# A change to a kernel

A Trainium2 kernel in Tile for eight cores. Each change is traced through the code before it is run; then its result is given, and at the end why.

## The inputs

From the reference program:

~~~python
D_MODEL = 2048
BATCH = 1
SEQ = 256
DEPTH = 1
HEAD_DIM = 128
GDN_HEADS = 8
MOBA_HEADS = 8
GDN_WIDTH = GDN_HEADS * HEAD_DIM
MOBA_WIDTH = MOBA_HEADS * HEAD_DIM
MIX_WIDTH = GDN_WIDTH + MOBA_WIDTH
CONV_WIDTH = 4
GDN_CHUNK = 64
MOBA_BLOCK = 256
MOBA_TOPK = 3
MOBA_Q_CHUNK = 32
N_GROUPS = 4
EXPERTS_PER_GROUP = 8
N_EXPERTS = N_GROUPS * EXPERTS_PER_GROUP
TOPK_IN_GROUP = 2
D_EXPERT = 512
EXPERT_ROW_BLOCK = 128
RMS_EPS = 1e-6
NEG_INF = -1e30
IN_SPLITS = (GDN_WIDTH, GDN_WIDTH, GDN_WIDTH, GDN_WIDTH, GDN_HEADS, GDN_HEADS, MOBA_WIDTH, MOBA_WIDTH, MOBA_WIDTH)
IN_PROJ_WIDTH = 4 * GDN_WIDTH + 2 * GDN_HEADS + 3 * MOBA_WIDTH
kernel_name = 'hybrid_gdn_moba_hier_moe_block'
~~~

The reference program's inputs, by name, type and shape, before any split over the cores:

~~~text
x: bfloat16 [1, 256, 2048]
norm_mix_w: bfloat16 [1, 2048]
w_in: bfloat16 [1, 2048, 7184]
gdn_conv_w: bfloat16 [1, 4, 3072]
gdn_A_log: bfloat16 [1, 8]
gdn_dt_bias: bfloat16 [1, 8]
gdn_out_norm_w: bfloat16 [1, 128]
moba_out_norm_w: bfloat16 [1, 128]
w_out: bfloat16 [1, 2048, 2048]
norm_ffn_w: bfloat16 [1, 2048]
w_router_group: bfloat16 [1, 2048, 4]
b_router_group: bfloat16 [1, 4]
w_router_expert: bfloat16 [1, 2048, 32]
b_router_expert: bfloat16 [1, 32]
w_expert_gate: bfloat16 [1, 32, 2048, 512]
w_expert_up: bfloat16 [1, 32, 2048, 512]
w_expert_down: bfloat16 [1, 32, 512, 2048]
norm_final_w: bfloat16 [2048]
~~~

## The kernel

This version passes the check below. Parts that the changes do not touch are left out, as marked.

~~~python
import numpy as np
import concourse.bass as bass
import concourse.tile as tile
from concourse import mybir
BF = mybir.dt.bfloat16
F32 = mybir.dt.float32
AL = mybir.AluOpType
AF = mybir.ActivationFunctionType
AX = mybir.AxisListType
W8 = ("core_a", "core_b", "hbm")
EPS = 1e-6
SYNC = mybir.DependencyInfo(mybir.DependencyClass.Sync, mybir.DependencyReason.DATA)
GROUPS = [list(range(8))]
def input_shard_spec():
    return {
        "w_out": (None, None, ("core_b", "hbm")),
        "gdn_A_log": (None, W8),
        "gdn_dt_bias": (None, W8),
        "w_router_group": (None, ("core_b", "hbm"), None),
        "w_router_expert": (None, ("core_b", "hbm"), None),
        "w_expert_gate": (None, W8, None, None),
        "w_expert_up": (None, W8, None, None),
        "w_expert_down": (None, W8, None, None),
    }
def kernel(tc, ins, outs):
    nc = tc.nc
    V, A, G, T, S = nc.vector, nc.scalar, nc.gpsimd, nc.tensor, nc.sync
# ... lines 28 to 38 left out
    with ExitStack() as es:
        const = es.enter_context(tc.sbuf_pool(name="const", bufs=1))
        W = es.enter_context(tc.sbuf_pool(name="wexp", bufs=1))
        SLOT = 16384
        lay = {"off": 4 * SLOT}
        def wtile(shape, nm, nbytes):
            t_ = W.tile([128] + shape, BF, name=nm, offset=lay["off"])
            lay["off"] += nbytes
            assert lay["off"] <= 8 * SLOT
            return t_
        def slot_tile(i):
            return W.tile([128, 16, 512], BF, name=f"wsl{i}", offset=(i % 8) * SLOT)
        ps = es.enter_context(tc.psum_pool(name="ps", bufs=2))
        def pt(tag, bufs, dt=F32):
            n = 512 if dt == F32 else 1024
            return ps.tile([128, n], dt, name="ps_" + tag, tag=tag, bufs=bufs)
        pa = lambda dt=F32: pt("a", 2, dt)
        pb = lambda dt=F32: pt("b", 2, dt)
        pc = lambda dt=F32: pt("c", 4, dt)
        esA = ExitStack()
        big = esA.enter_context(tc.sbuf_pool(name="bigA", bufs=1))
        A.preload_act_table_set("natural_log_exp_and_others")
        idf = const.tile([128, 128], F32, name="idf")
        G.memset(idf[:], 1.0)
        G.affine_select(out=idf[:], in_=idf[:], compare_op=AL.is_equal, fill=0.0, base=0, pattern=[[-1, 128]], channel_multiplier=1)
        idb = const.tile([128, 128], BF, name="idb")
        G.tensor_copy(idb[:], idf[:])
        ones = const.tile([128, 128], F32, name="ones")
        V.memset(ones[:], 1.0)
        epsc = const.tile([128, 1], F32, name="epsc")
        V.memset(epsc[:], EPS)
        lnsc = const.tile([128, 1], F32, name="lnsc")
        V.memset(lnsc[:], float(-0.5 * np.log(128.0)))
        SL4, SL5, SL6, SL7 = 4 * SLOT, 5 * SLOT, 6 * SLOT, 7 * SLOT
        def wat(shape, nm, off, dt=BF):
            return W.tile([128] + shape, dt, name=nm, offset=off)
        xr = [wat([2048], f"xr{t}", SL6 + 4096 * t) for t in range(2)]
        for t in range(2):
            S.dma_start(out=xr[t][:], in_=ins["x"][0, t * 128:(t + 1) * 128, :])
        wn = const.tile([128, 16], BF, name="wn")
        A.dma_start(out=wn[:], in_=ins["norm_mix_w"][0, :].rearrange("(p k) -> p k", k=16))
        cw = const.tile([12, 128], BF, name="cw")
        A.dma_start(out=cw[:], in_=ins["gdn_conv_w"][0, :, :].rearrange("j (s c) -> (j s) c", s=3)[:, bass.ds(pid * 128, 128)])
        alog = const.tile([128, 1], BF, name="alog")
        A.dma_start(out=alog[:], in_=ins["gdn_A_log"][0:1, 0:1].broadcast_to([128, 1]))
        dtb = const.tile([128, 1], BF, name="dtb")
        A.dma_start(out=dtb[:], in_=ins["gdn_dt_bias"][0:1, 0:1].broadcast_to([128, 1]))
        offs = {"k": 1024, "q": 0, "v": 2048, "z": 3072, "mq": 4112, "mk": 5136, "mv": 6160}
        place = {"k": SL6 + 8192, "q": SL6 + 12288, "mv": SL6, "z": SL6 + 4096, "v": SL4, "mq": SL4 + 8192, "mk": SL4 + 12288}
        wsec = {}
        def load_sec(s):
            wsec[s] = wat([16, 128], "w_" + s, place[s])
            S.dma_start(
                out=wsec[s][:],
                in_=ins["w_in"][0, :, bass.ds(pid * 128 + offs[s], 128)].rearrange("(p k) c -> p k c", k=16))
        load_sec("k")
        wab = wat([16, 16], "wab", SL4 + 4096)
        S.dma_start(out=wab[:], in_=ins["w_in"][0, :, 4096:4112].rearrange("(p k) c -> p k c", k=16))
        for s in ("q", "mq", "mk", "v"):
            load_sec(s)
        ctab = const.tile([128, 1], F32, name="ctab")
        G.dma_start(out=ctab[:], in_=tab_d[bass.ds(pid, 1), :, :].rearrange("o p c -> (o p) c"))
        gw = const.tile([128, 1], BF, name="gw")
        G.dma_start(out=gw[:], in_=ins["gdn_out_norm_w"][0, :].rearrange("(p o) -> p o", o=1))
        mw = const.tile([128, 1], BF, name="mw")
        G.dma_start(out=mw[:], in_=ins["moba_out_norm_w"][0, :].rearrange("(p o) -> p o", o=1))
        nfr = const.tile([128, 512], BF, name="nfr")
        G.dma_start(out=nfr[:], in_=ins["norm_ffn_w"][0:1, bass.ds((pid % 4) * 512, 512)].broadcast_to([128, 512]))
        nfo = const.tile([128, 4], BF, name="nfo")
        G.dma_start(out=nfo[:], in_=ins["norm_ffn_w"][0, bass.ds((pid % 4) * 512, 512)].rearrange("(k p) -> p k", k=4))
        wrb = const.tile([128, 4, 36], BF, name="wrb")
        G.dma_start(out=wrb[:, :, 0:4], in_=ins["w_router_group"][0, :, :].rearrange("(k p) g -> p k g", k=4))
        G.dma_start(out=wrb[:, :, 4:36], in_=ins["w_router_expert"][0, :, :].rearrange("(k p) g -> p k g", k=4))
        brb = const.tile([128, 36], BF, name="brb")
        G.dma_start(out=brb[:, 0:4], in_=ins["b_router_group"][0:1, :].broadcast_to([128, 4]))
        G.dma_start(out=brb[:, 4:36], in_=ins["b_router_expert"][0:1, :].broadcast_to([128, 32]))
        wt = {}
        nload = [0]
        gates = {}
        def gate(d_):
            nload[0] += 1
            if nload[0] in gates:
                tc.add_manual_dep(d_.ins, gates[nload[0]].name, SYNC, reason="send first")
        def load_w(nm, e):
            t_ = slot_tile(len(wt))
            src = ins["w_expert_" + ("gate" if nm == "g" else "up")]
            for h in range(2):
                d_ = S.dma_start(out=t_[:, 8 * h:8 * h + 8, :],
                            in_=src[0, e, :, :].rearrange("(p k) c -> p k c", k=16)[:, 8 * h:8 * h + 8, :])
                gate(d_)
            wt[nm, e] = t_
        def load_d(q):
            t_ = slot_tile(len(wt))
            for e in range(4):
                S.dma_start(out=t_[:, 4 * e:4 * e + 4, :],
                            in_=ins["w_expert_down"][0, e, :, 512 * q:512 * q + 512].rearrange("(k p) c -> p k c", p=128))
            wt["d", q] = t_
        UO = const.tile([128, 256], F32, name="UO")
        G.memset(UO[:], 1.0)
        G.affine_select(out=UO[:, 0:128], in_=UO[:, 0:128], compare_op=AL.is_ge, fill=0.0, base=0, pattern=[[1, 128]], channel_multiplier=-1)
        SU = const.tile([128, 128], F32, name="SU")
        G.tensor_tensor(SU[:], UO[:, 0:128], idf[:], AL.subtract)
        SUb = const.tile([128, 128], BF, name="SUb")
        G.tensor_copy(SUb[:], SU[:])
        onesb = const.tile([128, 128], BF, name="onesb")
        G.memset(onesb[:], 1.0)
        def same_block(nm, b):
            m = big.tile([128, 128], F32, name=nm)
            n = 128 // b
            G.memset(m[:], 1.0)
            m3 = m[:].rearrange("p (n b) -> p n b", b=b)
            G.affine_select(out=m3, in_=m3, compare_op=AL.is_ge, fill=0.0, base=0, pattern=[[-b, n], [0, b]], channel_multiplier=1)
            G.affine_select(out=m3, in_=m3, compare_op=AL.is_ge, fill=0.0, base=b - 1, pattern=[[b, n], [0, b]], channel_multiplier=-1)
            return m
# ... lines 153 to 155 left out
        d64 = big.tile([128, 128], F32, name="d64")
# ... lines 157 to 161 left out
        M1 = big.tile([128, 384], F32, name="M1")
# ... lines 163 to 165 left out
        M2 = big.tile([128, 128], F32, name="M2")
        G.tensor_scalar(M2[:], m16[:], -1e30, 1e30, AL.mult, AL.add)
        G.affine_select(out=M2[:], in_=M2[:], compare_op=AL.is_gt, fill=1e30, base=0, pattern=[[-1, 128]], channel_multiplier=1)
        blk4 = const.tile([128, 128], F32, name="blk4")
# ... lines 170 to 173 left out
        iota64 = const.tile([128, 64], F32, name="iota64")
        G.iota(iota64[:], [[1, 64]], base=1, channel_multiplier=0, allow_small_or_imprecise_dtypes=True)
        alb = big.tile([128, 384], F32, name="alb")
        G.iota(alb[:, 0:128], [[-1, 128]], base=0, channel_multiplier=1, allow_small_or_imprecise_dtypes=True)
        G.iota(alb[:, 128:384], [[-1, 256]], base=128, channel_multiplier=1, allow_small_or_imprecise_dtypes=True)
        G.tensor_scalar(alb[:], alb[:], ctab[:, 0:1], None, AL.mult)
        G.affine_select(out=alb[:, 0:128], in_=alb[:, 0:128], compare_op=AL.is_ge, fill=-1e30, base=0, pattern=[[-1, 128]], channel_multiplier=1)
        G.affine_select(out=alb[:, 128:384], in_=alb[:, 128:384], compare_op=AL.is_ge, fill=-1e30, base=128, pattern=[[-1, 256]], channel_multiplier=1)
        wnf = const.tile([128, 16], F32, name="wnf")
        V.tensor_copy(wnf[:], wn[:])
        late = tc.keep_in_program_order
        def rsq(out, in_, scale, bias=None, extra=None):
            A.activation(out, in_, AF.Ln, bias=epsc[:, 0:1], scale=scale)
            if extra is None:
                A.activation(out, out, AF.Exp, scale=-0.5)
            else:
                A.activation(out, out, AF.Exp, scale=-0.5, bias=extra)
        mix = {nm: const.tile([128, 8, 2, 128], BF, name="mix" + nm) for nm in ("g", "m")}
        Lall = const.tile([128, 8, 37], F32, name="Lall")
        Xall = const.tile([128, 2, 2048], BF, name="Xall", tag="Xall")
        ssx = const.tile([128, 3], F32, name="ssx")
# ... lines 195 to 197 left out
        rstd = const.tile([128, 2], F32, name="rstd")
# ... lines 199 to 201 left out
        for g in range(4):
            p_ = pa(BF) if g < 2 else pc(BF)
            p3 = p_[:].rearrange("p (k t) -> p k t", k=4)
            for kk in range(4):
                for t in range(2):
                    T.transpose(p3[:, kk, t * 128:(t + 1) * 128], xr[t][:, g * 4 + kk::16], idb[:])
            xps.append(p3)
        V.tensor_tensor_reduce(junkA[:, 0:1024], xr[1][:, 0:1024], xr[1][:, 0:1024], 1.0, 0.0, AL.mult, AL.add, ssx[:, 1:2])
        korder = [g * 4 + kk for g0 in (0, 2) for kk in range(4) for g in (g0, g0 + 1)]
        for k in korder:
            src = xps[k // 4][:, k % 4, :]
            A.activation(xhi[:, k, :], src, AF.Identity, scale=wnf[:, k:k + 1])
            V.scalar_tensor_tensor(xlo[:, k, :], src, wnf[:, k:k + 1], xhi[:, k, :], AL.mult, AL.subtract)
        late(A.activation(junkA[:, 1024:2048], xr[1][:, 1024:2048], AF.Square, accum_out=ssx[:, 2:3]))
        V.tensor_tensor(ssx[:, 1:2], ssx[:, 1:2], ssx[:, 2:3], AL.add)
        rsq(rstd[:], ssx[:, 0:2], 1.0 / 2048)
        for s in ("mv", "z"):
            load_sec(s)
        xown = const.tile([128, 512], BF, name="xown")
        S.dma_start(out=xown[:], in_=ins["x"][0, :, :].rearrange("(p h) (q n) -> h q p n", h=2, q=4)[bass.ds(pid // 4, 1), bass.ds(pid % 4, 1), :, :].rearrange("h q p n -> (h q p) n"))
        wout = wat([16, 512], "wout", SL7)
        S.dma_start(out=wout[:], in_=ins["w_out"][0, :, :].rearrange("(k p) c -> p k c", p=128))
        permf = big.tile([128, 263], F32, name="permf")
        S.dma_start(out=permf[:], in_=perm_d[:, :])
        nfin = const.tile([128, 512], BF, name="nfin")
        S.dma_start(out=nfin[:], in_=ins["norm_final_w"][:].rearrange("(o q n) -> o q n", o=1, q=4).broadcast_to([32, 4, 512]))
        p_ = pa(BF)
        T.transpose(p_[:, 0:12], cw[:], idb[0:12, 0:12])
        cwf = const.tile([128, 12], F32, name="cwf")
        V.tensor_copy(cwf[:], p_[:, 0:12])
        def bcast_rows(dst_ps, col2, lhs_tmp_name):
            for t in range(2):
                b_ = big.tile([128, 128], F32, name=lhs_tmp_name, tag="bc", bufs=2)
                V.tensor_scalar(b_[:], ones[:], col2[:, t:t + 1], None, AL.mult)
                T.matmul(dst_ps[:, t * 128:(t + 1) * 128], b_[:], idf[:], start=True, stop=True)
        p_ = pc()
        bcast_rows(p_, rstd, "rb")
        rbc = big.tile([128, 256], F32, name="rbc")
        V.tensor_copy(rbc[:], p_[:, 0:256])
        dtbf = const.tile([128, 1], F32, name="dtbf")
        late(V.tensor_copy(dtbf[:], dtb[:]))
        negA = const.tile([128, 1], F32, name="negA")
        late(A.activation(negA[:], alog[:], AF.Exp))
        def proj_T(sec):
            p_ = pb()
            for j, xx in enumerate((xhi, xlo)):
                for i, k in enumerate(korder):
                    T.matmul(p_[:, 0:256], wsec[sec][:, k, :], xx[:, k, :], start=(i == 0 and j == 0), stop=(i == 15 and j == 1))
            return p_
        def proj_N(w, n):
            p_ = pb()
            for t in range(2):
                for j, xx in enumerate((xhi, xlo)):
                    for i, k in enumerate(korder):
                        T.matmul(p_[:, t * n:(t + 1) * n], xx[:, k, t * 128:(t + 1) * 128], w[:, k, :],
                                 start=(i == 0 and j == 0), stop=(i == 15 and j == 1))
            return p_[:, 0:2 * n].rearrange("p (t n) -> p t n", t=2)
        xpad = wat([3, 259], "xpad", SL4 + 4608, F32)
        V.memset(xpad[:, :, 0:3], 0.0)
        sil = big.tile([128, 3, 256], F32, name="sil")
        def sigm(out, in_):
            A.activation(out, in_, AF.Exp, scale=-1.0)
            A.activation(out, out, AF.Ln, bias=ones[:, 0:1])
            A.activation(out, out, AF.Exp, scale=-1.0)
        sidx = {"q": 0, "k": 1, "v": 2}
        nrm = {}
        def conv_sec(s):
            i = sidx[s]
            p_ = proj_T(s)
            V.tensor_tensor(xpad[:, i, 3:259], p_[:, 0:256], rbc[:], AL.mult)
            y = big.tile([128, 256], F32, name="ycv", tag="ycv", bufs=2)
            sg_ = big.tile([128, 256], F32, name="sgm", tag="sgm", bufs=2)
            V.tensor_scalar(y[:], xpad[:, i, 0:256], cwf[:, i:i + 1], None, AL.mult)
            for j in range(1, 4):
                V.scalar_tensor_tensor(y[:], xpad[:, i, j:j + 256], cwf[:, 3 * j + i:3 * j + i + 1], y[:], AL.mult, AL.add)
            V.tensor_scalar(y[:], y[:], -40.0, None, AL.max)
            sigm(sg_[:], y[:])
            V.tensor_tensor(sil[:, i, :], y[:], sg_[:], AL.mult)
        def l2n(s):
            i = sidx[s]
            sq = big.tile([128, 256], F32, name="sq", tag="sq", bufs=1)
            A.activation(sq[:], sil[:, i, :], AF.Square)
            p_ = pc()
            T.matmul(p_[:, 0:256], ones[:], sq[:], start=True, stop=True)
            rr = big.tile([128, 256], F32, name="rr", tag="rr", bufs=1)
            rsq(rr[:], p_[:, 0:256], 1.0, extra=lnsc[:, 0:1] if s == "q" else None)
            o = big.tile([128, 256], F32, name="n_" + s)
            V.tensor_tensor(o[:], sil[:, i, :], rr[:], AL.mult)
            nrm[s] = o
# ... lines 291 to 294 left out
        aco = const.tile([128, 2], F32, name="aco")
        bco = const.tile([128, 2], F32, name="bco")
        absb = const.tile([128, 2, 16], F32, name="absb")
        V.tensor_copy(absb[:], pab)
        V.tensor_tensor(bco[:].rearrange("p (t o) -> p t o", o=1), absb[:, :, bass.ds(pid, 1)], rstd[:].rearrange("p (t o) -> p t o", o=1), AL.mult)
        V.tensor_tensor(aco[:].rearrange("p (t o) -> p t o", o=1), absb[:, :, bass.ds(pid + 8, 1)], rstd[:].rearrange("p (t o) -> p t o", o=1), AL.mult)
        beta = const.tile([128, 2], F32, name="beta")
        A.activation(beta[:], bco[:], AF.Exp, scale=-1.0)
        V.tensor_scalar(beta[:], beta[:], 1.0, None, AL.add)
        V.reciprocal(beta[:], beta[:])
        V.tensor_scalar(aco[:], aco[:], dtbf[:, 0:1], None, AL.add)
        sp = const.tile([128, 2], F32, name="sp")
        V.scalar_tensor_tensor(sp[:], aco[:], -1.0, aco[:], AL.mult, AL.min)
        A.activation(sp[:], sp[:], AF.Exp)
        A.activation(sp[:], sp[:], AF.Ln, bias=ones[:, 0:1])
        gco = const.tile([128, 2], F32, name="gco")
        V.scalar_tensor_tensor(gco[:], aco[:], 0.0, sp[:], AL.max, AL.add)
        V.tensor_scalar(gco[:], gco[:], negA[:, 0:1], -1.0, AL.mult, AL.mult)
        pg = pc()
        gb = [big.tile([128, 128], F32, name=f"gb{t}", tag="bc", bufs=2) for t in range(2)]
# ... lines 315 to 322 left out
        Gs = big.tile([128, 258], F32, name="Gs")
        V.tensor_copy(Gs[:], pg[:, 0:258])
        nbeta = const.tile([128, 2], F32, name="nbeta")
# ... lines 326 to 328 left out
        D1 = big.tile([128, 384], F32, name="D1")
# ... lines 330 to 332 left out
        D2 = big.tile([128, 2, 128], F32, name="D2")
# ... lines 334 to 338 left out
        nkb = big.tile([128, 256], F32, name="nkb")
# ... lines 340 to 346 left out
        ST = big.tile([128, 384], F32, name="ST")
        V.tensor_tensor(ST[:], pkk[:, 0:384], D1[:], AL.mult)
        STd = [ST[:, 0:128], ST[:, 256:384]]
        DA = D1
        G.tensor_tensor(DA[:, 0:128], D1[:, 0:128], idf[:], AL.add)
        G.tensor_tensor(DA[:, 256:384], D1[:, 256:384], idf[:], AL.add)
        def two(nm, tag=None, bufs=1):
            return big.tile([128, 2, 128], F32, name=nm, tag=tag or nm, bufs=bufs)
        def one(nm, tag, bufs=4):
            return big.tile([128, 128], F32, name=nm, tag=tag, bufs=bufs)
# ... lines 357 to 363 left out
        for nm, dm in (("16", d16), ("32", d32), ("64", d64)):
# ... lines 365 to 392 left out
        for nm in ("16", "32", "64"):
            Y = [0, 0]
            for b in range(2):
                py = pc()
                T.matmul(py[:, 0:128], stm[nm][:, b, :], P[b][:], start=True, stop=True)
                Y[b] = one(f"Y{nm}_{b}", "Y")
                A.copy(Y[b][:], py[:, 0:128])
            for b in range(2):
                px = pc()
                T.matmul(px[:, 0:128], Y[b][:], PT[b][:], start=True, stop=True)
                if nm != "64":
                    T.matmul(px[:, 128:256], PT[b][:], Y[b][:], start=True, stop=True)
                    n_ = one(f"D{nm}_{b}", "P")
                    V.tensor_tensor(n_[:], px[:, 128:256], P[b][:], AL.add)
                    P[b] = n_
                n_ = one(f"DT{nm}_{b}", "PT")
                V.tensor_tensor(n_[:], px[:, 0:128], PT[b][:], AL.add)
                PT[b] = n_
        gwf = const.tile([128, 1], F32, name="gwf")
        late(V.tensor_copy(gwf[:], gw[:]))
        mwf = const.tile([128, 1], F32, name="mwf")
        late(V.tensor_copy(mwf[:], mw[:]))
        permb = const.tile([128, 263], BF, name="permb")
        late(V.tensor_copy(permb[:], permf[:]))
        wrf = const.tile([128, 4, 36], F32, name="wrf")
        late(V.tensor_tensor(wrf[:], wrb[:], nfo[:].rearrange("p (k o) -> p k o", o=1).broadcast_to([128, 4, 36]), AL.mult))
        brf = const.tile([128, 36], F32, name="brf")
        late(V.tensor_copy(brf[:], brb[:]))
        last = {}
        def finish(po_, gate, wcol, nm, rs):
            og = two("og" + nm, "og", 1)
            for t in range(2):
                if gate is not None:
                    V.scalar_tensor_tensor(og[:, t, :], po_[:, t * 128:(t + 1) * 128], rs[:, t:t + 1], gate[:, t, :], AL.mult, AL.mult)
                else:
                    V.tensor_scalar(og[:, t, :], po_[:, t * 128:(t + 1) * 128], rs[:, t:t + 1], None, AL.mult)
            pt_ = pa()
            for t in range(2):
                T.transpose(pt_[:, t * 128:(t + 1) * 128], og[:, t, :], idf[:])
            mine = wat([2, 4, 2, 128], "mine" + nm, SL6 + (8192 if nm == "m" else 12288))
            src = pt_[:, 0:256].rearrange("p (t h) -> p h t", h=2)
            A.activation(mine[:, :, 0, 0, :], src, AF.Identity, scale=wcol[:, 0:1])
            V.scalar_tensor_tensor(mine[:, :, 0, 1, :], src, wcol[:, 0:1], mine[:, :, 0, 0, :], AL.mult, AL.subtract)
            for h in range(2):
                last[nm] = V.tensor_copy(mine[:, h, 1:4, :, :].rearrange("p q h t -> p q (h t)"),
                              mine[:, h, 0:1, :, :].rearrange("p q h t -> p q (h t)").broadcast_to([128, 3, 256]))
            return mine
        junk = big.tile([128, 128], F32, name="junk", tag="junk", bufs=1)
# ... lines 441 to 446 left out
        AT = big.tile([128, 384], F32, name="AT")
        V.tensor_tensor(AT[:], pqk[:, 0:384], DA[:], AL.mult)
        mqT = big.tile([128, 256], F32, name="mqT")
        mkT = big.tile([128, 256], F32, name="mkT")
        p_ = proj_T("mq")
        V.tensor_tensor(mqT[:], p_[:, 0:256], rbc[:], AL.mult)
        p_ = proj_T("mk")
# ... lines 454 to 457 left out
        sc = big.tile([128, 384], F32, name="sc")
        V.scalar_tensor_tensor(sc[:], psc[:, 0:384], float(128 ** -0.5), alb[:], AL.mult, AL.add)
        mx = const.tile([128, 2], F32, name="mx")
        V.tensor_reduce(mx[:, 0:1], sc[:, 0:128], AX.X, AL.max)
        V.tensor_reduce(mx[:, 1:2], sc[:, 128:384], AX.X, AL.max)
        V.tensor_scalar(mx[:], mx[:], -1.0, None, AL.mult)
        sm = const.tile([128, 2], F32, name="sm")
        A.activation(sc[:, 0:128], sc[:, 0:128], AF.Exp, bias=mx[:, 0:1], accum_out=sm[:, 0:1])
        A.activation(sc[:, 128:384], sc[:, 128:384], AF.Exp, bias=mx[:, 1:2], accum_out=sm[:, 1:2])
        ppt = pa()
        for b in range(3):
            T.transpose(ppt[:, b * 128:(b + 1) * 128], sc[:, b * 128:(b + 1) * 128], idf[:])
        scT = big.tile([128, 384], F32, name="scT")
        A.copy(scT[:], ppt[:, 0:384])
        conv_sec("v")
        pv = pa()
        Rv = two("Rv")
        for t in range(2):
            T.transpose(pv[:, t * 128:(t + 1) * 128], sil[:, 2, t * 128:(t + 1) * 128], idf[:])
            A.activation(Rv[:, t, :], pv[:, t * 128:(t + 1) * 128], AF.Identity, scale=beta[:, t:t + 1])
        X = two("Xs")
# ... lines 479 to 483 left out
        Z = big.tile([128, 128], F32, name="Z")
        V.tensor_tensor(Z[:], pz[:, 0:128], Rv[:, 1, :], AL.add)
        px = pc()
        T.matmul(px[:, 0:128], PT[1][:], Z[:], start=True, stop=True)
# ... lines 488 to 500 left out
        ssm = const.tile([128, 2], F32, name="ssm")
# ... lines 502 to 506 left out
        rsm = const.tile([128, 2], F32, name="rsm")
        rsq(rsm[:], ssm[:], 1.0 / 128)
        V.tensor_tensor(rsm[:], rsm[:], sm[:], AL.mult)
        mine_m = finish(pom, None, mwf, "m", rsm)
        pzz = proj_N(wsec["z"], 128)
        sz = two("sz")
        ez = big.tile([128, 256], F32, name="ez", tag="sgm", bufs=2)
# ... lines 514 to 516 left out
        V.tensor_tensor(sz[:].rearrange("p t n -> p (t n)"), sz[:].rearrange("p t n -> p (t n)"), ez[:], AL.mult)
        sso = const.tile([128, 2], F32, name="sso")
        for t in range(2):
            A.activation(junk[:], po[:, t * 128:(t + 1) * 128], AF.Square, accum_out=sso[:, t:t + 1])
        rso = const.tile([128, 2], F32, name="rso")
        rsq(rso[:], sso[:], 1.0 / 128)
        mine_g = finish(po, sz, gwf, "g", rso)
        gates[11] = last["g"].ins
        load_w("g", 0)
        load_w("g", 1)
        load_w("u", 0)
        load_w("u", 1)
        load_w("g", 2)
        load_w("g", 3)
        for i, (nm, mine) in enumerate((("m", mine_m), ("g", mine_g))):
            cc.remote_dma_broadcast_einops(mix[nm][:].rearrange("p r h t -> p r (h t)"), mine[:].rearrange("p a q h t -> p (a q) (h t)"),
                                           remote_sem=cc.sems[i], rearrange="R p S f -> S p R f")
            cc.wait_inc(cc.sems[i], 16, acquire=[mix[nm][:]])
        esA.close()
        pB = es.enter_context(tc.sbuf_pool(name="bigB", bufs=1, reuse_waits="tile"))
        if True:
            pu = pb()
            for nm, base in (("m", 8), ("g", 0)):
                for r in range(8):
                    for h in range(2):
                        T.matmul(pu[:], mix[nm][:, r, h, :], wout[:, base + r, :],
                                 start=(base == 8 and r == 0 and h == 0), stop=(base == 0 and r == 7 and h == 1))
            u = pB.tile([128, 512], F32, name="u", tag="u", bufs=1)
            uT = pB.tile([128, 4, 128], F32, name="uT")
            usq = pB.tile([128, 512], F32, name="usq", tag="usq", bufs=1)
            V.tensor_tensor(u[:], pu[:], xown[:], AL.add)
            Lmine = pB.tile([128, 37], F32, name="Lmine")
            Xmine = pB.tile([128, 512], BF, name="Xmine", tag="fin", bufs=1)
            V.tensor_tensor(Xmine[:], u[:], nfr[:], AL.mult)
            ub = pB.tile([128, 512], BF, name="ub")
            A.copy(ub[:], u[:])
            A.activation(usq[:], u[:], AF.Square, accum_out=Lmine[:, 36:37])
            pxt = pa()
            for ct in range(4):
                T.transpose(pxt[:, ct * 128:(ct + 1) * 128], u[:, ct * 128:(ct + 1) * 128], idf[:])
            V.tensor_copy(uT[:, 0:2, :].rearrange("p k t -> p (k t)"), pxt[:, 0:256])
            A.copy(uT[:, 2:4, :].rearrange("p k t -> p (k t)"), pxt[:, 256:512])
            prt = pc()
            for ct in range(4):
                T.matmul(prt[:, 0:36], uT[:, ct, :], wrf[:, ct, :], start=(ct == 0), stop=(ct == 3))
            sent = V.tensor_copy(Lmine[:, 0:36], prt[:, 0:36])
            cc.remote_dma_broadcast_einops(Lall[:], Lmine[:], remote_sem=cc.sems[2], repeat="R p f -> S p R f")
            cc.remote_dma_broadcast_einops(Xall[:].rearrange("p t (q c) -> p (t q) c", q=4), Xmine[:], remote_sem=cc.sems[3], repeat="R p c -> S p R c")
            cc.wait_inc(cc.sems[2], 16, acquire=[Lall[:]])
            cc.wait_inc(cc.sems[3], 16, acquire=[Xall[:]])
        cce.close()
        acc = pB.tile([128, 2, 37], F32, name="acc")
        V.tensor_reduce(acc[:], Lall[:].rearrange("p (t r) f -> p t f r", t=2), AX.X, AL.add)
        r2 = pB.tile([128, 2], F32, name="r2")
        rsq(r2[:].rearrange("p (t o) -> p t o", o=1), acc[:, :, 36:37], 1.0 / 2048)
        lg = pB.tile([128, 2, 36], F32, name="lg")
        for t in range(2):
            V.scalar_tensor_tensor(lg[:, t, :], acc[:, t, 0:36], r2[:, t:t + 1], brf[:], AL.mult, AL.add)
        gm = pB.tile([128, 2], F32, name="gm")
        V.tensor_reduce(gm[:], lg[:, :, 0:4], AX.X, AL.max)
        ngm = pB.tile([128, 2], F32, name="ngm")
        V.tensor_scalar(ngm[:], gm[:], -1.0, None, AL.mult)
        gmask = pB.tile([128, 2, 4], F32, name="gmask")
        V.tensor_tensor(gmask[:], lg[:, :, 0:4], gm[:].rearrange("p (t o) -> p t o", o=1).broadcast_to([128, 2, 4]), AL.is_ge)
        V.tensor_scalar(gmask[:], gmask[:], 1.0, 1e30, AL.subtract, AL.mult)
        ge = pB.tile([128, 2, 4], F32, name="ge")
        gs = pB.tile([128, 2], F32, name="gs")
        for t in range(2):
            A.activation(ge[:, t, :], lg[:, t, 0:4], AF.Exp, bias=ngm[:, t:t + 1], accum_out=gs[:, t:t + 1])
        le = pB.tile([128, 2, 32], F32, name="le")
        V.tensor_tensor(le[:].rearrange("p t (g e) -> p t g e", g=4), lg[:, :, 4:36].rearrange("p t (g e) -> p t g e", g=4),
                        gmask[:].rearrange("p t (g o) -> p t g o", o=1).broadcast_to([128, 2, 4, 8]), AL.add)
        top = pB.tile([128, 2, 8], F32, name="top")
        for t in range(2):
            V.max(top[:, t, :], le[:, t, :])
        ev = pB.tile([128, 2, 4], F32, name="ev")
        dv = pB.tile([128, 2], F32, name="dv")
        v1 = top[:, :, 0:1]
        V.tensor_tensor(ev[:], le[:, :, bass.ds(pid * 4, 4)], v1.broadcast_to([128, 2, 4]), AL.subtract)
        M = pB.tile([128, 2, 4], F32, name="M")
        V.tensor_tensor(M[:], le[:, :, bass.ds(pid * 4, 4)], top[:, :, 1:2].broadcast_to([128, 2, 4]), AL.is_ge)
        V.tensor_tensor(dv[:].rearrange("p (t o) -> p t o", o=1), top[:, :, 1:2], v1, AL.subtract)
        A.activation(ev[:], ev[:], AF.Exp)
        A.activation(dv[:], dv[:], AF.Exp)
        V.scalar_tensor_tensor(dv[:], dv[:], 1.0, gs[:], AL.add, AL.mult)
        V.reciprocal(dv[:], dv[:])
        gt = pB.tile([128, 2, 4], F32, name="gt")
        V.tensor_tensor(gt[:], ev[:], M[:], AL.mult)
        V.tensor_tensor(gt[:], gt[:], dv[:].rearrange("p (t o) -> p t o", o=1).broadcast_to([128, 2, 4]), AL.mult)
        Mb = pB.tile([128, 2, 4], BF, name="Mb")
# ... lines 607 to 613 left out
        pos = pB.tile([128, 2, 4], F32, name="pos")
        V.scalar_tensor_tensor(pos[:].rearrange("p t e -> p (t e)"), ppos[:, 0:8], 1.0, M[:].rearrange("p t e -> p (t e)"), AL.add, AL.mult)
        T.matmul(ppos[:, 8:12], onesb[:], Mb[:, 0, :], start=True, stop=False)
        T.matmul(ppos[:, 8:12], onesb[:], Mb[:, 1, :], start=False, stop=True)
        cnt = pB.tile([128, 1], mybir.dt.int32, name="cnt")
        V.tensor_reduce(cnt[:], ppos[:, 8:12], AX.X, AL.max)
        val = pB.tile([128, 2, 5], F32, name="val")
        V.tensor_copy(val[:, :, 0:1], r2[:].rearrange("p (t o) -> p t o", o=1))
        V.tensor_copy(val[:, :, 1:5], gt[:])
        vhl = pB.tile([128, 2, 10], BF, name="vhl")
        V.tensor_copy(vhl[:, :, 0:5], val[:])
        V.tensor_tensor(vhl[:, :, 5:10], val[:], vhl[:, :, 0:5], AL.subtract)
        Sel = pB.tile([128, 2, 256], BF, name="Sel")
# ... lines 627 to 630 left out
        ovf = pB.tile([128, 2, 2048], BF, name="ovf")
        G.memset(ovf[:], 0.0)
        most = nc.values_load(cnt[0:1, 0:1], min_val=0, max_val=256)
        with tc.If(most > 64):
            gov = pB.tile([128, 4, 2], F32, name="gov")
            for t in range(2):
                V.scalar_tensor_tensor(gov[:, :, t], pos[:, t, :], 64.5, gt[:, t, :], AL.is_ge, AL.mult)
            with tc.For_i(0, 8, 1) as it:
                e, t = it // 2, it % 2
                rc = pB.tile([128, 2], F32, name="rc")
                V.tensor_copy(rc[:, 0:1], r2[:, bass.ds(t, 1)])
                V.tensor_copy(rc[:, 1:2], gov[:].rearrange("p e t -> p (e t)")[:, bass.ds(it, 1)])
                XF = pB.tile([128, 2, 2048], BF, name="XF", tag="XT", bufs=1)
                V.tensor_copy(XF[:, 1:2, :], Xall[:, bass.ds(t, 1), :])
                for k in range(16):
                    if k % 4 == 0:
                        p_ = pc()
                    T.matmul(p_[:, k % 4 * 128:k % 4 * 128 + 128], XF[:, 1, k::16], idb[:], start=True, stop=True)
                    if k % 4 == 3:
                        V.tensor_copy(XF[:, 0, (k - 3) * 128:(k + 1) * 128], p_[:])
                wgu, pgu = {}, {}
                for i, nm in enumerate(("gate", "up")):
                    wgu[nm] = W.tile([128, 16, 512], BF, name=f"of_{nm}", offset=(6 + i) * SLOT)
                    S.dma_start(out=wgu[nm][:], in_=ins["w_expert_" + nm][0, bass.ds(e, 1), :, :].rearrange("o (p k) c -> p (o k) c", k=16))
                    pgu[nm] = pb()
                    for k in range(16):
                        T.matmul(pgu[nm][:], XF[:, 0, k * 128:(k + 1) * 128], wgu[nm][:, k, :], start=(k == 0), stop=(k == 15))
                sg = pB.tile([128, 512], F32, name="sg", tag="sg", bufs=1)
                hs = pB.tile([128, 512], F32, name="hs", tag="hs", bufs=1)
                hh = pB.tile([128, 512], BF, name="hh", tag="hh", bufs=1)
                V.tensor_scalar(hs[:], pgu["gate"][:], rc[:, 0:1], -40.0, AL.mult, AL.max)
                sigm(sg[:], hs[:])
                V.tensor_tensor(sg[:], sg[:], hs[:], AL.mult)
                V.scalar_tensor_tensor(hh[:], pgu["up"][:], rc[:, 0:1], sg[:], AL.mult, AL.mult)
                ph = pa(BF)
                for f in range(4):
                    T.transpose(ph[:, f * 128:(f + 1) * 128], hh[:, f * 128:(f + 1) * 128], idb[:])
                hF = pB.tile([128, 4, 256], BF, name="hF", tag="hT", bufs=1)
                V.tensor_copy(hF[:, :, 0:128], ph[:, 0:512].rearrange("p (f s) -> p f s", f=4))
                wd = W.tile([128, 4, 2048], BF, name="of_d", offset=6 * SLOT)
                S.dma_start(out=wd[:], in_=ins["w_expert_down"][0, bass.ds(e, 1), :, :].rearrange("o (k p) c -> p (o k) c", p=128))
                for q in range(4):
                    p_ = pc()
                    for f in range(4):
                        T.matmul(p_[:], hF[:, f, 0:128], wd[:, f, 512 * q:512 * q + 512], start=(f == 0), stop=(f == 3))
                    oq = ovf[:, bass.ds(t, 1), 512 * q:512 * q + 512].rearrange("p o c -> p (o c)")
                    V.scalar_tensor_tensor(oq, p_[:], rc[:, 1:2], oq, AL.mult, AL.add)
        load_w("u", 2)
        load_w("u", 3)
        for q in range(4):
            load_d(q)
        slv = pB.tile([128, 2, 10], F32, name="slv")
        psl = pc()
        for st in range(2):
            for t in range(2):
                T.matmul(psl[:, st * 10:st * 10 + 10], Sel[:, t, st * 128:(st + 1) * 128], vhl[:, t, :], start=(t == 0), stop=(t == 1))
        V.tensor_copy(slv[:].rearrange("p s f -> p (s f)"), psl[:, 0:20])
        V.tensor_tensor(slv[:, :, 0:5], slv[:, :, 0:5], slv[:, :, 5:10], AL.add)
        gsl = pB.tile([128, 2], F32, name="gsl")
        for st in range(2):
            for j in range(2):
                V.tensor_copy(gsl[64 * j:64 * j + 64, st:st + 1], slv[64 * j:64 * j + 64, st, 1 + 2 * st + j:2 + 2 * st + j])
        XT = pB.tile([128, 16, 256], BF, name="XT", tag="XT", bufs=1)
        for g in range(8):
# ... lines 695 to 699 left out
            if g % 2 == 0:
                A.copy(XT[:, 2 * g:2 * g + 2, :].rearrange("p k s -> p (k s)"), p_[:])
            else:
                V.tensor_copy(XT[:, 2 * g:2 * g + 2, :].rearrange("p k s -> p (k s)"), p_[:])
        pst = pa(BF)
        SelT = pB.tile([128, 2, 256], BF, name="SelT")
        for st in range(2):
            for t in range(2):
                T.transpose(pst[:, st * 256 + t * 128:st * 256 + (t + 1) * 128], Sel[:, t, st * 128:(st + 1) * 128], idb[:])
        A.copy(SelT[:].rearrange("p s t -> p (s t)"), pst[:, 0:512])
        hT = pB.tile([128, 4, 256], BF, name="hT", tag="hT", bufs=1)
        for st in range(2):
            pgu = {}
            for nm in ("g", "u"):
                p_ = pb()
                for k in range(16):
                    for j in range(2):
                        e = 2 * st + j
                        T.matmul(p_[64 * j:64 * j + 64, :], XT[:, k, 64 * e:64 * e + 64], wt[nm, e][:, k, :],
                                 start=(k == 0), stop=(k == 15))
                pgu[nm] = p_
            sg = pB.tile([128, 512], F32, name="sg", tag="sg", bufs=1)
            hs = pB.tile([128, 512], F32, name="hs", tag="hs", bufs=1)
            hh = pB.tile([128, 512], BF, name="hh", tag="hh", bufs=1)
            V.tensor_scalar(hs[:], pgu["g"][:], slv[:, st, 0:1], -40.0, AL.mult, AL.max)
            sigm(sg[:], hs[:])
            V.tensor_tensor(sg[:], sg[:], hs[:], AL.mult)
            V.scalar_tensor_tensor(hh[:], pgu["u"][:], slv[:, st, 0:1], sg[:], AL.mult, AL.mult)
            ph = pa(BF)
            for f in range(4):
                T.transpose(ph[:, f * 128:(f + 1) * 128], hh[:, f * 128:(f + 1) * 128], idb[:])
            V.tensor_copy(hT[:, :, st * 128:(st + 1) * 128], ph[:, 0:512].rearrange("p (f s) -> p f s", f=4))
        recv = [pB.tile([128, 2, 512], BF, name=f"recv{q}") for q in range(4)]
        xres = pB.tile([128, 512], BF, name="xres")
        every = const.tile([128, 8, 512], BF, name="every", tag="Xall")
        with tc.collective(replica_groups=GROUPS, shared_outs=[r_[:] for r_ in recv] + [xres[:], every[:]], sems=6) as cc:
            cc.remote_dma_broadcast_einops(xres[:], ub[:], remote_sem=cc.sems[4], rearrange="R (S p) n -> S (R p) n")
            pred = pa()
            for q in range(4):
                yb = pB.tile([128, 2, 512], BF, name="yb", tag="yb", bufs=2)
                for st in range(2):
                    p_ = pc()
                    for f in range(4):
                        for j in range(2):
                            e = 2 * st + j
                            T.matmul(p_[64 * j:64 * j + 64, :], hT[:, f, 64 * e:64 * e + 64], wt["d", q][:, 4 * e + f, :],
                                     start=(f == 0), stop=(f == 3))
                    A.activation(yb[:, st, :], p_[:], AF.Identity, scale=gsl[:, st:st + 1])
                part = pB.tile([128, 2, 512], BF, name="part", tag="part", bufs=2)
                for t in range(2):
# ... lines 750 to 753 left out
                    for st in range(2):
                        T.matmul(p_[:], SelT[:, st, t * 128:(t + 1) * 128], yb[:, st, :], start=(st == 0 and not viaPE), stop=(st == 1))
                    if viaPE:
                        A.copy(part[:, t, :], p_[:])
                    else:
                        V.tensor_tensor(part[:, t, :], p_[:], ovf[:, t, 512 * q:512 * q + 512], AL.add)
                cc.remote_dma_broadcast_einops(recv[q][:].rearrange("p h n -> p (h n)"), part[:].rearrange("p h n -> p (h n)"),
                                               remote_sem=cc.sems[q], rearrange="R (S p) n -> S (R p) n")
# ... lines 762 to 768 left out
            ssf = pB.tile([128, 1], F32, name="ssf")
            jf = pB.tile([128, 512], F32, name="jf", tag="usq", bufs=1)
# ... lines 771 to 773 left out
            rf = pB.tile([128, 1], F32, name="rf")
            rsq(rf[:], pf[:, 0:1], 1.0 / 2048)
            fin = pB.tile([128, 512], BF, name="fin", tag="fin", bufs=1)
# ... lines 777 to 780 left out
        S.dma_start(out=dst[:, 0:4, :], in_=every[:, 0:4, :])
        A.dma_start(out=dst[:, 4:8, :], in_=every[:, 4:8, :])
~~~

## The check

Each version is built for the chip and then run in the instruction-level simulator with its race detector on. The run must end, and the outputs must be finite and agree with the reference within bounds. A version can fail by a data race, a semaphore race, a deadlock, NaN or inf, wrong values, a read of memory that it has not written, or a refusal by the build. The simulator fills memory that was never written with NaN and refuses most reads of bytes that still belong to an earlier tile. Tile gives a tile its slot at its first write; tiles of one tag take their slots in the order in which the code first writes them, while other ready work may be reordered; a deadlock over slots is found when the kernel is built.

## Change 1, to the kernel above

~~~diff
--- before.py
+++ after.py
@@ -58,6 +58,16 @@
         esA = ExitStack()
         big = esA.enter_context(tc.sbuf_pool(name="bigA", bufs=1))
         A.preload_act_table_set("natural_log_exp_and_others")
+        dum = const.tile([128, 512], BF, name="dum")
+        V.memset(dum[:], 0.0)
+        def warm(n, after=None):
+            p_ = pa()
+            if after is not None:
+                late(T.matmul(p_[0:1, 0:1], after, after, start=True, stop=True))
+            for _ in range(n):
+                late(T.matmul(p_[:], dum[:, 0:128], dum[:], start=True, stop=True))
+        late = tc.keep_in_program_order
+        warm(8)
         idf = const.tile([128, 128], F32, name="idf")
         G.memset(idf[:], 1.0)
         G.affine_select(out=idf[:], in_=idf[:], compare_op=AL.is_equal, fill=0.0, base=0, pattern=[[-1, 128]], channel_multiplier=1)
@@ -181,7 +191,6 @@
         G.affine_select(out=alb[:, 128:384], in_=alb[:, 128:384], compare_op=AL.is_ge, fill=-1e30, base=128, pattern=[[-1, 256]], channel_multiplier=1)
         wnf = const.tile([128, 16], F32, name="wnf")
         V.tensor_copy(wnf[:], wn[:])
-        late = tc.keep_in_program_order
         def rsq(out, in_, scale, bias=None, extra=None):
             A.activation(out, in_, AF.Ln, bias=epsc[:, 0:1], scale=scale)
             if extra is None:
@@ -520,7 +529,9 @@
             A.activation(junk[:], po[:, t * 128:(t + 1) * 128], AF.Square, accum_out=sso[:, t:t + 1])
         rso = const.tile([128, 2], F32, name="rso")
         rsq(rso[:], sso[:], 1.0 / 128)
+        warm(5)
         mine_g = finish(po, sz, gwf, "g", rso)
+        warm(6)
         gates[11] = last["g"].ins
         load_w("g", 0)
         load_w("g", 1)
@@ -528,6 +539,7 @@
         load_w("u", 1)
         load_w("g", 2)
         load_w("g", 3)
+        load_w("u", 2)
         for i, (nm, mine) in enumerate((("m", mine_m), ("g", mine_g))):
             cc.remote_dma_broadcast_einops(mix[nm][:].rearrange("p r h t -> p r (h t)"), mine[:].rearrange("p a q h t -> p (a q) (h t)"),
                                            remote_sem=cc.sems[i], rearrange="R p S f -> S p R f")
@@ -541,30 +553,35 @@
                     for h in range(2):
                         T.matmul(pu[:], mix[nm][:, r, h, :], wout[:, base + r, :],
                                  start=(base == 8 and r == 0 and h == 0), stop=(base == 0 and r == 7 and h == 1))
-            u = pB.tile([128, 512], F32, name="u", tag="u", bufs=1)
-            uT = pB.tile([128, 4, 128], F32, name="uT")
+            u = pB.tile([128, 512], F32, name="u", tag="sg", bufs=1)
+            uT = pB.tile([128, 4, 128], F32, name="uT", tag="hs", bufs=1)
             usq = pB.tile([128, 512], F32, name="usq", tag="usq", bufs=1)
-            V.tensor_tensor(u[:], pu[:], xown[:], AL.add)
+            for h in range(2):
+                V.tensor_tensor(u[:, 256 * h:256 * h + 256], pu[:, 256 * h:256 * h + 256], xown[:, 256 * h:256 * h + 256], AL.add)
             Lmine = pB.tile([128, 37], F32, name="Lmine")
             Xmine = pB.tile([128, 512], BF, name="Xmine", tag="fin", bufs=1)
-            V.tensor_tensor(Xmine[:], u[:], nfr[:], AL.mult)
             ub = pB.tile([128, 512], BF, name="ub")
             A.copy(ub[:], u[:])
             A.activation(usq[:], u[:], AF.Square, accum_out=Lmine[:, 36:37])
-            pxt = pa()
+            pxt, pxt2 = pa(), pa()
             for ct in range(4):
-                T.transpose(pxt[:, ct * 128:(ct + 1) * 128], u[:, ct * 128:(ct + 1) * 128], idf[:])
+                T.transpose((pxt, pxt2)[ct // 2][:, ct % 2 * 128:(ct % 2 + 1) * 128], u[:, ct * 128:(ct + 1) * 128], idf[:])
             V.tensor_copy(uT[:, 0:2, :].rearrange("p k t -> p (k t)"), pxt[:, 0:256])
-            A.copy(uT[:, 2:4, :].rearrange("p k t -> p (k t)"), pxt[:, 256:512])
+            A.copy(uT[:, 2:4, :].rearrange("p k t -> p (k t)"), pxt2[:, 0:256])
+            V.tensor_tensor(Xmine[:], u[:], nfr[:], AL.mult)
             prt = pc()
             for ct in range(4):
                 T.matmul(prt[:, 0:36], uT[:, ct, :], wrf[:, ct, :], start=(ct == 0), stop=(ct == 3))
             sent = V.tensor_copy(Lmine[:, 0:36], prt[:, 0:36])
             cc.remote_dma_broadcast_einops(Lall[:], Lmine[:], remote_sem=cc.sems[2], repeat="R p f -> S p R f")
             cc.remote_dma_broadcast_einops(Xall[:].rearrange("p t (q c) -> p (t q) c", q=4), Xmine[:], remote_sem=cc.sems[3], repeat="R p c -> S p R c")
+            xsent = next(i_ for i_ in reversed(nc.cur_bb.bb.instructions) if "RemoteDMA" in type(i_).__name__)
             cc.wait_inc(cc.sems[2], 16, acquire=[Lall[:]])
             cc.wait_inc(cc.sems[3], 16, acquire=[Xall[:]])
         cce.close()
+        gates[15] = gates[16] = xsent
+        load_w("u", 3)
+        warm(4)
         acc = pB.tile([128, 2, 37], F32, name="acc")
         V.tensor_reduce(acc[:], Lall[:].rearrange("p (t r) f -> p t f r", t=2), AX.X, AL.add)
         r2 = pB.tile([128, 2], F32, name="r2")
@@ -572,6 +589,7 @@
         lg = pB.tile([128, 2, 36], F32, name="lg")
         for t in range(2):
             V.scalar_tensor_tensor(lg[:, t, :], acc[:, t, 0:36], r2[:, t:t + 1], brf[:], AL.mult, AL.add)
+        warm(3, lg[:, 0, 0:1])
         gm = pB.tile([128, 2], F32, name="gm")
         V.tensor_reduce(gm[:], lg[:, :, 0:4], AX.X, AL.max)
         ngm = pB.tile([128, 2], F32, name="ngm")
@@ -586,6 +604,7 @@
         le = pB.tile([128, 2, 32], F32, name="le")
         V.tensor_tensor(le[:].rearrange("p t (g e) -> p t g e", g=4), lg[:, :, 4:36].rearrange("p t (g e) -> p t g e", g=4),
                         gmask[:].rearrange("p t (g o) -> p t g o", o=1).broadcast_to([128, 2, 4, 8]), AL.add)
+        warm(3, le[:, 0, 0:1])
         top = pB.tile([128, 2, 8], F32, name="top")
         for t in range(2):
             V.max(top[:, t, :], le[:, t, :])
@@ -617,6 +636,7 @@
         T.matmul(ppos[:, 8:12], onesb[:], Mb[:, 1, :], start=False, stop=True)
         cnt = pB.tile([128, 1], mybir.dt.int32, name="cnt")
         V.tensor_reduce(cnt[:], ppos[:, 8:12], AX.X, AL.max)
+        warm(3)
         val = pB.tile([128, 2, 5], F32, name="val")
         V.tensor_copy(val[:, :, 0:1], r2[:].rearrange("p (t o) -> p t o", o=1))
         V.tensor_copy(val[:, :, 1:5], gt[:])
@@ -650,7 +670,7 @@
                         V.tensor_copy(XF[:, 0, (k - 3) * 128:(k + 1) * 128], p_[:])
                 wgu, pgu = {}, {}
                 for i, nm in enumerate(("gate", "up")):
-                    wgu[nm] = W.tile([128, 16, 512], BF, name=f"of_{nm}", offset=(6 + i) * SLOT)
+                    wgu[nm] = wt["u", 2 + i]
                     S.dma_start(out=wgu[nm][:], in_=ins["w_expert_" + nm][0, bass.ds(e, 1), :, :].rearrange("o (p k) c -> p (o k) c", k=16))
                     pgu[nm] = pb()
                     for k in range(16):
@@ -667,16 +687,16 @@
                     T.transpose(ph[:, f * 128:(f + 1) * 128], hh[:, f * 128:(f + 1) * 128], idb[:])
                 hF = pB.tile([128, 4, 256], BF, name="hF", tag="hT", bufs=1)
                 V.tensor_copy(hF[:, :, 0:128], ph[:, 0:512].rearrange("p (f s) -> p f s", f=4))
-                wd = W.tile([128, 4, 2048], BF, name="of_d", offset=6 * SLOT)
-                S.dma_start(out=wd[:], in_=ins["w_expert_down"][0, bass.ds(e, 1), :, :].rearrange("o (k p) c -> p (o k) c", p=128))
+                wd = wt["u", 2][:].rearrange("p (f q) c -> p f (q c)", f=4)
+                S.dma_start(out=wd, in_=ins["w_expert_down"][0, bass.ds(e, 1), :, :].rearrange("o (k p) c -> p (o k) c", p=128))
                 for q in range(4):
                     p_ = pc()
                     for f in range(4):
                         T.matmul(p_[:], hF[:, f, 0:128], wd[:, f, 512 * q:512 * q + 512], start=(f == 0), stop=(f == 3))
                     oq = ovf[:, bass.ds(t, 1), 512 * q:512 * q + 512].rearrange("p o c -> p (o c)")
                     V.scalar_tensor_tensor(oq, p_[:], rc[:, 1:2], oq, AL.mult, AL.add)
-        load_w("u", 2)
-        load_w("u", 3)
+            for e in (2, 3):
+                S.dma_start(out=wt["u", e][:], in_=ins["w_expert_up"][0, e, :, :].rearrange("(p k) c -> p k c", k=16))
         for q in range(4):
             load_d(q)
         slv = pB.tile([128, 2, 10], F32, name="slv")
~~~

### Trace

1. The hunks in order.
- Early constants: adds `dum` ([128,512] BF), helper `warm` (tag "a" PSUM tiles) and `warm(8)`; `late` moves up.
- Around `finish(po, ...)`: `warm(5)`, `warm(6)`.
- Loads: `load_w("u", 2)` moves before the mix broadcasts, into slot 6.
- Mixing block: `u` takes tag "sg", `uT` tag "hs"; the add into `u` is in halves; `pxt` is split into `pxt` and `pxt2`; `Xmine` is written later; `xsent` is picked out.
- After `cce.close()`: `gates[15]`, `gates[16]`, `load_w("u", 3)`, `warm(4)`.
- Routing: `warm(3, lg[:, 0, 0:1])`, `warm(3, le[:, 0, 0:1])`, `warm(3)`.
- Overflow branch: `wgu`/`wd` become `wt["u", 2]` and `wt["u", 3]`, with reloads at the end of the `If`.

2. `warm(8)`: does `late` exist when called? `late = tc.keep_in_program_order` is on the line before the call, so the closure finds it. `dum` is written by `V.memset(dum[:], 0.0)` before any read. The matmul has a 128-column stationary operand and 512 moving columns into fp32, 512 × 4 = 2048 bytes, one bank. Zeros times zeros give 0. The eight matmuls write the same tile from TensorE, and the Trainium skill's TensorE page states that MATMULs complete in program order. Nothing unsafe here.

3. Tag "a" has two slots. Does `warm` starve anyone? A warm tile is written only by matmuls whose inputs are `dum` or an `after` column, so it is released without any later consumer. In `finish`, `pt_ = pa()` follows `warm(5)`, then `warm(6)` follows that. The slot of `warm(5)` needs nothing but earlier tag "a" tiles to be released. The allocations of `po` and `pom` are in left-out lines; even if `po` held one "a" slot, the other would cycle through warm and `pt_`. `pxt, pxt2 = pa(), pa()` takes both slots; the transposes fill them, V and A drain them, and no third tile of the tag is needed before then.

4. Loads: counts are g0 1–2, g1 3–4, u0 5–6, u1 7–8, g2 9–10, g3 11–12, u2 13–14, u3 15–16. So gate 11 still catches g3, and 15 and 16 catch both halves of u3. `slot_tile(len(wt))` gives u2 slot 6, u3 slot 7, then the four `load_d` tiles slots 8..11 mod 8 = 0..3, the same slots as before.

5. Slot 6 spans SL6 to SL6+16384. `mine` for "m" lies at SL6+8192 and for "g" at SL6+12288, each 2·4·2·128·2 = 4096 bytes. Does `load_w("u", 2)`, coded before the broadcasts that read `mine`, overwrite them? A tile gets its place at first write, and the release of `mine` depends on all its accessors, the broadcasts included. So the u2 DMA must be held until both sends have read. Can that close a cycle? The broadcasts need `mine` and the peers, not u2; the next tile, u3, is coded after the send of `Xmine`. Other ready work may pass u2, so the hold ends.

6. u3 goes to slot 7, where `wout` sat. Its last readers are the `pu` matmuls, coded earlier. The gate to `xsent` is a dependency on an earlier instruction; the send depends on `Xmine`, not on u3. The search for `"RemoteDMA"` needs one such instruction in the current block, and the broadcast lines just above are where it would come from; its class name is not printed.

7. `u` under "sg" is 512 × 4 = 2048 bytes, as is `sg`; `uT` is 4 × 128 × 4 = 2048 bytes, as is `hs`. Is `u` still read when `sg` is first written? Readers of `u` are `ub`, `usq`, four transposes and `Xmine`, all traced before the `If`. The halves 0:256 and 256:512 cover all of `u`. `pxt` carries ct 0,1 and `pxt2` ct 2,3 at columns 0:256, matching the two copies; V and A now read separate banks. `Xmine` is written after the copies but before its broadcast.

8. Overflow branch: `wgu["gate"]` and `wgu["up"]` are [128,16,512] tiles, the DMA shape. `wd` is the view `p (f q) c -> p f (q c)` with f=4, q=4: [128,4,2048]. In an iteration the matmuls on `wgu["gate"]` come before the `wd` DMA, a tracked write-after-read. Trip 0 and trip 7 both refill the tiles before use. After the loop, still inside the `If`, both u2 and u3 are reloaded from `w_expert_up[0, e]` for e = 2, 3, so the main path sees the right weights whether or not the branch ran.

9. `warm(3, lg[:, 0, 0:1])`: stationary and moving are both [128,1] fp32, so the output [1,1] is the sum over 128 partitions of lg². Logits are moderate, so it is finite. The following `dum` matmul with `start=True` overwrites it. Legal.

10. `warm(3, le[:, 0, 0:1])`: what values are in that column? `gmask` is first 1 or 0 by `is_ge`, then `V.tensor_scalar(gmask[:], gmask[:], 1.0, 1e30, AL.subtract, AL.mult)` makes it 0 for the best group and -1e30 for every other. `le` adds that to the logits, so column 0 (group 0, expert 0) is near -1e30 for every token of tile 0 whose best group is not 0. With four groups and 128 tokens, many such tokens exist.

11. The matmul `T.matmul(p_[0:1, 0:1], after, after, ...)` squares it: (-1e30)·(-1e30) = 1e60, above the fp32 limit of about 3.4e38. The Trainium skill's PSUM page states that the TensorE output accumulates in fp32, so the word becomes +inf. Does something close this? The next `dum` matmul overwrites the element with 0 and nobody reads the inf, so outputs would not show it. But the check names NaN or inf as a failure in its own right, not only in outputs. The printed kernel also clamps at -40.0 before every exp in `conv_sec` and the expert path, although a saturated exp would still end in sigmoid 0; that care fits a run in which an intermediate inf is not tolerated.

12. `warm(3)` after `cnt` takes a free "a" slot and multiplies zeros; `warm(4)` likewise.

13. Weighing: the slot 6 prefetch is the riskiest address change and is closed by the release of `mine` waiting for its broadcasts. The remaining fault is the squared mask column, which overflows on every schedule and every core. The only doubt is whether an inf in a scratch PSUM word, later overwritten and never read, counts. The forecast is a failure through inf on the way.

Verdict before the run: it produces NaN or inf (chance of passing: 30 in 100).

### Result

The version passed the check.

## Why change 1 passed

A near version was refused by the build:

~~~text
ValueError: Not enough space for pool "bigB" with 51.84375 kb per partition, max_allocated=0 in MemoryType.SB. There was 51.71875 kb per partition left
Pool allocated at kernel.py:633
~~~

From that version to this one:

~~~diff
--- before.py
+++ after.py
@@ -554,6 +554,6 @@
                         T.matmul(pu[:], mix[nm][:, r, h, :], wout[:, base + r, :],
                                  start=(base == 8 and r == 0 and h == 0), stop=(base == 0 and r == 7 and h == 1))
-            u = pB.tile([128, 512], F32, name="u", tag="u", bufs=1)
-            uT = pB.tile([128, 4, 128], F32, name="uT")
+            u = pB.tile([128, 512], F32, name="u", tag="sg", bufs=1)
+            uT = pB.tile([128, 4, 128], F32, name="uT", tag="hs", bufs=1)
             usq = pB.tile([128, 512], F32, name="usq", tag="usq", bufs=1)
             for h in range(2):
~~~

SBUF space is where it could most easily have broken. `dum = const.tile([128, 512], BF, name="dum")` adds 512 × 2 = 1024 bytes per partition, 1 kb, to pool "const", which stays open while "bigB" is placed.

The near version has the same `dum` but keeps `u` under its own tag "u" and `uT` under a default tag. Its message asks for 51.84375 kb with 51.71875 kb left: short by 0.125 kb, 128 bytes. Without `dum` there would have been 52.71875 kb, a fit by 0.875 kb (this sum follows from the message and the size of `dum`).

The lines that keep this version right are `tag="sg", bufs=1` on `u` and `tag="hs", bufs=1` on `uT`. Each tile is 2048 bytes, the same as `sg` and `hs`, so the request falls by 4 kb to 47.84375 kb, inside 51.71875 by 3.875 kb. The deciding rule, that a pool must fit in what is left, comes from the message.

Sharing is sound in time: the copy to `ub`, the Square, the transposes and the `Xmine` multiply that read `u`, and the router matmuls that read `uT`, are coded before any `sg` or `hs` is first written.

The prefetch into slot 6 rests on the release of the "mine" tiles, which depends on all their accessors, both broadcasts included.

On a chip. No chip run of this version is shown, and a pass in the simulator leaves that open.

The trace in hindsight. Step 11 went wrong. "the check names NaN or inf as a failure in its own right, not only in outputs" was applied to a dead scratch word that nothing consumes. The square of -1e30 does exceed fp32, so an inf there is likely, but no run prints that word. In the printed code `late(T.matmul(p_[:], dum[:, 0:128], dum[:], start=True, stop=True))` overwrites the whole bank with zeros, and no line reads a `warm` tile. The Trainium skill's PSUM page says a first matmul of a group overwrites instead of adding. If the word did become inf, the pass shows that this did not fail the check.

The appeal to the -40.0 clamps was also no evidence: those guard values that are used later. Step 13 carried the error on: "overflows on every schedule and every core" is not shown by any printed line, and "The only doubt" left out the SBUF space on which the near version failed.

Step 2 ended "Nothing unsafe here" without weighing the 1 kb that `dum` takes, and step 7 gave the 2048-byte sizes only as a question of lifetime. The retagging frees 4 kb against the 1 kb of `dum`.

To carry over. When a change adds a warm-up tile and also retags other tiles, set the bytes added against the bytes freed; and before forecasting a failure from an inf in scratch, look for a reader of that word before it is overwritten.
